# A change to a kernel

A Trainium2 kernel in Tile. Each change is traced through the code before it is run; then its result is given, and at the end why.

## The inputs

From the reference program:

~~~python
D_MODEL = 2048
BATCH = 1
SEQ = 512
DEPTH = 1
DIFF_HEADS = 8
DIFF_QK_DIM = 64
DIFF_V_DIM = 128
DIFF_WIDTH = DIFF_HEADS * DIFF_V_DIM
SSD_HEADS = 8
SSD_HEAD_DIM = 64
SSD_WIDTH = SSD_HEADS * SSD_HEAD_DIM
SSD_GROUPS = 2
SSD_STATE = 128
SSD_CONV = 4
SSD_CHUNK = 128
SSD_CONV_DIM = SSD_WIDTH + 2 * SSD_GROUPS * SSD_STATE
XATTN_HEADS = 4
XATTN_HEAD_DIM = 128
XATTN_WIDTH = XATTN_HEADS * XATTN_HEAD_DIM
MEM_LEN = 256
D_MIX = DIFF_WIDTH + SSD_WIDTH + XATTN_WIDTH
ROPE_THETA = 10000.0
Q_BLOCK = 128
NORM_EPS = 1e-6
IN_SPLITS = (
    2 * DIFF_HEADS * DIFF_QK_DIM,
    2 * DIFF_HEADS * DIFF_QK_DIM,
    DIFF_WIDTH,
    DIFF_WIDTH,
    SSD_WIDTH,
    SSD_CONV_DIM,
    SSD_HEADS,
    XATTN_WIDTH,
    XATTN_WIDTH,
)
D_IN = sum(IN_SPLITS)
kernel_name = 'hymba_diffattn_ssd_memxattn_layer'
~~~

The reference program's inputs, by name, type and shape:

~~~text
x: float32 [1, 512, 2048]
mem: float32 [1, 256, 2048]
positions: int32 [1, 512]
pre_norm_w: float32 [1, 2048]
w_in: float32 [1, 2048, 6664]
lambda_q1: float32 [1, 64]
lambda_k1: float32 [1, 64]
lambda_q2: float32 [1, 64]
lambda_k2: float32 [1, 64]
diff_subln_w: float32 [1, 128]
conv_w: float32 [1, 4, 1024]
conv_b: float32 [1, 1024]
dt_bias: float32 [1, 8]
a_log: float32 [1, 8]
d_skip: float32 [1, 8]
ssd_norm_w: float32 [1, 512]
mem_norm_w: float32 [1, 2048]
w_mem_kv: float32 [1, 2048, 1024]
w_out: float32 [1, 2048, 2048]
post_norm_w: float32 [1, 2048]
~~~

## The kernel

This version passes the check below. Parts that the changes do not touch are left out, as marked.

~~~python
import math
from contextlib import ExitStack
import numpy as np
import concourse.bass as bass
import concourse.tile as tile
from concourse import mybir
from concourse.masks import make_identity
from concourse._compat import with_exitstack
F32 = mybir.dt.float32
F32R = mybir.dt.float32r
BF16 = mybir.dt.bfloat16
I32 = mybir.dt.int32
# ... lines 13 to 16 left out
P = 128
D = 2048
S = 512
KT = D // P
NT = S // P
M = 256
# ... lines 23 to 25 left out
MAGIC = 12582912.0
C_DQ, C_DK, C_DV, C_DG, C_Z, C_XBC, C_DT, C_XQ, C_XG = (
    0, 1024, 2048, 3072, 4096, 4608, 5632, 5640, 6152)
CHUNK = 1056
def _digits(value, widths):
    from fractions import Fraction
    out, rest = [], Fraction(value)
    for w in widths:
        if rest == 0:
            out.append(0.0)
            continue
        e = math.floor(math.log2(float(abs(rest))))
        unit = Fraction(2) ** (e - w + 1)
        part = Fraction(math.floor(rest / unit)) * unit
        out.append(float(part))
        rest -= part
    return out
def _two_pi():
    from fractions import Fraction
    return 2 * Fraction(
        314159265358979323846264338327950288419716939937510582097494459230781640628620899,
# ... lines 47 to 53 stand in the diff
                 lambda_q1, lambda_k1, lambda_q2, lambda_k2, diff_subln_w, conv_w, conv_b,
                 dt_bias, a_log, d_skip, ssd_norm_w, mem_norm_w, w_mem_kv, w_out,
                 post_norm_w, rope_cols, out):
    nc = tc.nc
    x2, mem2, out2 = x[0], mem[0], out[0]
    const = ctx.enter_context(tc.tile_pool(name="const", bufs=1))
    big = ctx.enter_context(tc.tile_pool(name="big", bufs=32))
    wpool = ctx.enter_context(tc.tile_pool(name="wpool", bufs=2))
    small = ctx.enter_context(tc.tile_pool(name="small", bufs=4))
    psd = ctx.enter_context(tc.tile_pool(name="psd", bufs=4, space=PSUM))
    pss = ctx.enter_context(tc.tile_pool(name="pss", bufs=1, space=PSUM))
    def bank(tag, name):
        if tag == "d":
            return psd.tile([P, 512], F32, tag="d", name=name)
        return pss.tile([P, 512], F32, tag=tag, name=name, bufs=2 if tag == "sc" else 1)
    def ft(pool, shape, tag, name, bufs=None, dt=F32):
        kw = {} if bufs is None else {"bufs": bufs}
        return pool.tile(shape, dt, tag=tag, name=name, **kw)
    def mm3(ps, ah, al, bh, bl, start, stop):
        nc.tensor.matmul(ps, ah, bh, start=start, stop=False)
        nc.tensor.matmul(ps, ah, bl, start=False, stop=False)
# ... lines 75 to 101 stand in the diff
    nc.gpsimd.memset(cmask, 0.0)
    nc.gpsimd.affine_select(out=cmask, in_=cmask, pattern=[[-1, P]], compare_op=ALU.is_ge,
                            fill=NEG, base=0, channel_multiplier=1)
    cmaskT = const.tile([P, P], F32, name="cmaskT")
    nc.gpsimd.memset(cmaskT, 0.0)
    nc.gpsimd.affine_select(out=cmaskT, in_=cmaskT, pattern=[[1, P]], compare_op=ALU.is_ge,
                            fill=NEG, base=0, channel_multiplier=-1)
    tri = const.tile([P, P], F32, name="tri")
    nc.gpsimd.memset(tri, 1.0)
    nc.gpsimd.affine_select(out=tri, in_=tri, pattern=[[1, P]], compare_op=ALU.is_ge,
                            fill=0.0, base=0, channel_multiplier=-1)
    ones = const.tile([P, P], F32, name="ones")
    nc.gpsimd.memset(ones, 1.0)
    ones128 = const.tile([P, P], F32, name="ones128")
    nc.gpsimd.memset(ones128, 1.0 / 128)
    ones256 = const.tile([P, P], F32, name="ones256")
    nc.gpsimd.memset(ones256, 1.0 / 256)
    chunks = []
    def plan(w, col0, ncols, nkt, dt_cols=None):
        for k0 in range(0, KT, nkt):
            chunks.append((w, col0, ncols, nkt, k0, dt_cols))
# ... lines 123 to 132 stand in the diff
    for c in range(2):
        plan(w_in, C_XG + 256 * c, 256, 4)
    for p in range(4):
        if p:
            plan(w_in, C_DV + 256 * p, 256, 4)
        plan(w_in, C_DQ + 256 * p, 256, 4)
# ... lines 139 to 149 stand in the diff
            return
        state["load"] += 1
        w, col0, ncols, nkt, k0, dtc = chunks[i]
        n1 = ncols + (8 if dtc is not None else 0)
        raw = ft(wpool, [P, CHUNK], "raw", f"raw{i}", 3)
        rv = raw[:, :nkt * n1].rearrange("p (k c) -> p k c", k=nkt)
        if w is w_out:
            k0 = KORDER_OUT[k0]
        src = w[0, k0 * P:(k0 + nkt) * P, :].rearrange("(k p) c -> p k c", p=P)
        nc.sync.dma_start(rv[:, :, :ncols], src[:, :, col0:col0 + ncols])
        if dtc is not None:
            nc.sync.dma_start(rv[:, :, ncols:], src[:, :, dtc:dtc + 8])
        raws[i] = (raw, nkt, n1)
    def split_chunk():
        i = state["split"]
        if i >= len(chunks):
            return
# ... lines 167 to 175 stand in the diff
        i = state["use"]
        state["use"] += 1
        while state["load"] < min(len(chunks), i + 3):
            load_chunk()
        while state["split"] < min(len(chunks), i + 2):
            split_chunk()
        return pieces.pop(i)
    def dense_ws(xT, n, name):
        ps = [bank("d", f"{name}_{c}") for c in range(2)]
        for ch in range(4):
            hi, lo = fetch()
            for kk in range(4):
                kt = 4 * ch + kk
                xh, xl = xT[kt]
                for c in range(2):
                    cs = slice(c * P, (c + 1) * P)
                    mm3(ps[c][:, :n], hi[:, kk, cs], lo[:, kk, cs], xh, xl,
                        kt == 0, kt == KT - 1)
        return ps
    def dense_xs(xT, nt, n, nkt, name, tags="dddd", korder=None):
        ps = [bank(tags[t], f"{name}_{t}") for t in range(nt)]
        for ch in range(KT // nkt):
            hi, lo = fetch()
            for kk in range(nkt):
                i = nkt * ch + kk
                kt = korder[i] if korder else i
                xh, xl = xT[kt]
                for t in range(nt):
                    tsl = slice(t * P, (t + 1) * P)
                    mm3(ps[t][:, :n], xh[:, tsl], xl[:, tsl], hi[:, kk], lo[:, kk],
                        i == 0, i == KT - 1)
        return ps
    def neg2_rstd(y, t, v):
        nc.scalar.activation(t, v, AF.Ln, bias=epsc)
        nc.scalar.activation(y, t, AF.Exp, scale=-0.5)
# ... lines 211 to 224 stand in the diff
        y = ft(small, [P, 1], "rs", f"rs_{name}")
        t = ft(small, [P, 1], "rt", f"rt_{name}")
        neg2_rstd(y, t, ss)
        nc.vector.tensor_scalar(y, y, -0.5, None, ALU.mult)
        return y
    mem_rows = []
    for t in range(2):
        r = ft(st, [P, D], "rows", f"mem_rows{t}", 4)
        for h in range(2):
# ... lines 234 to 260 stand in the diff
    rbc_ps = bank("tr", "rbc_ps")
    for t in range(2):
# ... lines 263 to 284 stand in the diff
        for t in range(NT):
            nc.tensor.transpose(tp[:, t * P:(t + 1) * P], x_rows[t][:, kt * P:(kt + 1) * P], ident)
        hh = ft(big, [P, 512], "big", f"hTh{kt}", dt=F32R)
        hl = ft(big, [P, 512], "big", f"hTl{kt}", dt=F32R)
        nc.scalar.activation(hh, tp, AF.Copy, scale=vcol("pre", kt))
        nc.vector.scalar_tensor_tensor(hl, tp, vcol("pre", kt), hh.bitcast(F32),
                                       ALU.mult, ALU.subtract)
        hT.append((hh, hl))
    for c in range(2):
        ps = dense_ws(memT, M, f"mk{c}")
        for i in range(2):
            h = 2 * c + i
            tmp = ft(mkv, [P, M], "mktmp", f"mktmp{h}", 2)
# ... lines 298 to 314 stand in the diff
        for i in range(2):
            h = 2 * c + i
            qh, ql = qs[i]
            pTh = ft(xp, [P, 2, S], "pTh", f"pTh{h}", 1, F32R)
            pTl = ft(xp, [P, 2, S], "pTl", f"pTl{h}", 1, F32R)
            for qp in range(2):
                sc = bank("sc", f"xsc{h}{qp}")
                for j in range(2):
                    qsl = slice((2 * qp + j) * P, (2 * qp + j + 1) * P)
                    mm3(sc[:, j * M:(j + 1) * M], qh[:, qsl], ql[:, qsl], mk_hi[:, h], mk_lo[:, h],
                        True, True)
                nm = ft(small, [P, 2], "xnm", f"xnm{h}{qp}")
# ... lines 327 to 333 stand in the diff
                                         bias=nm[:, j:j + 1], scale=XSC, accum_out=ls[:, j:j + 1])
                rl = ft(small, [P, 2], "xrl", f"xrl{h}{qp}")
                nc.vector.reciprocal(rl, ls)
                for j in range(2):
                    nc.vector.tensor_scalar(pt[:, j], pt[:, j], rl[:, j:j + 1], None, ALU.mult)
                tp = bank("tr", f"xtr{h}{qp}").rearrange("p (b q) -> p b q", b=2)
# ... lines 340 to 344 left out
                nc.scalar.activation(pTh[:, :, qq], tp, AF.Copy)
                sub_hi(pTl[:, :, qq], tp, pTh[:, :, qq])
            po = bank("av", f"xav{h}")
            for b in range(2):
                vs = slice(h * P, (h + 1) * P)
                mm3(po, mv_hi[:, b, vs], mv_lo[:, b, vs], pTh[:, b], pTl[:, b], b == 0, b == 1)
# ... lines 351 to 364 stand in the diff
    dsk = d_skip[0].rearrange("(i two) -> two i", two=2)
    for e in range(2):
        nc.scalar.dma_start(sml[e * 64:(e + 1) * 64, 16:20], dsk[e].partition_broadcast(64))
# ... lines 368 to 388 stand in the diff
    nc.vector.tensor_scalar(s1, ax, 2.0, None, ALU.add)
    nc.vector.reciprocal(s1, s1)
    nc.vector.tensor_tensor(s1, s1, ax, ALU.mult)
    nc.vector.tensor_tensor(s2, s1, s1, ALU.mult)
    nc.vector.tensor_scalar(pp, s2, 1.0 / 15, None, ALU.mult)
    for kk in (13, 11, 9, 7, 5, 3):
# ... lines 395 to 400 left out
    cp = bank("sc", "cum_ps")
    nc.tensor.matmul(cp[:, 0:32], tri, adt.rearrange("p c h -> p (c h)"), start=True, stop=True)
    nc.tensor.matmul(cp[:, 32:64], ones, adt.rearrange("p c h -> p (c h)"), start=True, stop=True)
    nc.vector.tensor_copy(acs.rearrange("p c h -> p (c h)"), cp[:, 0:32])
    nc.vector.tensor_copy(alast.rearrange("p c h -> p (c h)"), cp[:, 32:64])
# ... lines 406 to 411 stand in the diff
    for c in range(NT):
        nc.tensor.transpose(tp[:8, c * P:(c + 1) * P], acs[:, c], ident)
    nc.vector.tensor_copy(act[0:8], tp[:8])
    sub_hi(act[32:40], tp[:8], act[0:8])
    sel = ft(sp, [64, 8, P], "sel", "sel", dt=F32R)
    sel2 = ft(sp, [64, 4, 2, 64], "sel2", "sel2", dt=F32R)
    for b in range(2):
        rs = slice(32 * b, 32 * b + 32)
        idb = ident[rs, 32 * b:32 * b + 8]
# ... lines 421 to 428 stand in the diff
            acc = ft(slots_p, [P, S], f"s{b}", f"conv{b}")
            nc.scalar.activation(acc, ps[i], AF.Identity, bias=vcol("cb", b),
                                 scale=vcol("cw", 3 * 8 + b))
            for j in range(1, 4):
                nc.vector.scalar_tensor_tensor(acc[:, j:], ps[i][:, :S - j],
# ... lines 434 to 569 stand in the diff
        for part in TWO_PI_PARTS:
            V.scalar_tensor_tensor(ang, t1, -part, ang, ALU.mult, ALU.add)
    reduce_angle()
    V.scalar_tensor_tensor(ang, turn, float(_two_pi()), ang, ALU.mult, ALU.add)
# ... lines 574 to 585 stand in the diff
    nc.vector.tensor_tensor(lt[:, 0:2], lt[:, 0:2], lt[:, 2:4], ALU.mult)
    nc.vector.tensor_reduce(lam[:, 0:2], lt[:, 0:2], AX.X, ALU.add)
    nc.scalar.activation(lam[:, 0:2], lam[:, 0:2], AF.Exp)
    nc.vector.scalar_tensor_tensor(lam[:, 2:3], lam[:, 1:2], LAMBDA_INIT, lam[:, 0:1],
                                   ALU.subtract, ALU.subtract)
# ... lines 591 to 607 stand in the diff
        sw = ft(ap, [P, S], "sw", f"sw_{kind}{h}", 2)
        for b in range(4):
            nc.sync.dma_start(sw[32 * b:32 * b + 32], raw[32 * (b ^ 1):32 * (b ^ 1) + 32])
        nc.gpsimd.tensor_tensor(raw, raw, cosT, ALU.mult)
        nc.gpsimd.tensor_tensor(sw, sw, sinT, ALU.mult)
        nc.vector.tensor_tensor(raw, raw, sw, ALU.add)
        hi = ft(ap, [P, S], kind + "h", f"{kind}h{h}", 2, F32R)
        lo = ft(ap, [P, S], kind + "l", f"{kind}l{h}", 2, F32R)
# ... lines 616 to 618 left out
    DSC = 64 ** -0.5
    do = []
    def head(h, q, k, v):
        qh, ql = q
        kh, kl = k
        vh, vl = v
# ... lines 625 to 627 left out
        for i in range(NT):
            w = (i + 1) * P
            qs = slice(i * P, w)
            sc = [bank("sc", f"sc{h}{i}{c}") for c in range(2)]
            nm = ft(small, [P, 2], "nm", f"nm{h}{i}")
# ... lines 633 to 640 left out
            for c in range(2):
                nc.scalar.activation(pc[c][:, :w], sc[c][:, :w], AF.Exp, bias=nm[:, c:c + 1],
                                     scale=DSC, accum_out=ls[:, c:c + 1])
# ... lines 644 to 649 left out
            tp = bank("tr", f"atr{h}{i}").rearrange("p (j q) -> p j q", j=NT)
# ... lines 651 to 653 left out
            sub_hi(aTl[:, :i + 1, qs], tp[:, :i + 1], aTh[:, :i + 1, qs])
        po = bank("av", f"av{h}")
        for j in range(NT):
            qs = slice(j * P, S)
            mm3(po[:, qs], vh[:, j, vs], vl[:, j, vs], aTh[:, j, qs], aTl[:, j, qs],
                j == 0, j == NT - 1)
        osb = ft(ap, [P, S], "osb", f"osb{h}", 1)
        osq = ft(ap, [P, S], "osq", f"osq{h}", 1)
        nc.scalar.activation(osb, po, AF.Copy)
        nc.scalar.activation(osq, po, AF.Square)
        mp = bank("av", f"oms{h}")
        nc.tensor.matmul(mp, ones128, osq, start=True, stop=True)
        ry = ft(ap, [P, S], "ory", f"ory{h}", 1)
        neg2_rstd(ry, osq, mp)
        o = ft(slots_p, [P, S], f"s{h}", f"do{h}")
        nc.vector.scalar_tensor_tensor(o, osb, subc, ry, ALU.mult, ALU.mult)
        do.append(o)
    for p in range(4):
        if p:
            ps = dense_xs(hT, NT, 256, 4, f"v{p}")
            v_pair[p] = evac_v(ps, str(p))
        psq = dense_ws(hT, S, f"q{p}")
        q = [rope(psq[i], "q", 2 * p + i) for i in range(2)]
        psk = dense_ws(hT, S, f"k{p}")
        k = [rope(psk[i], "k", 2 * p + i) for i in range(2)]
        for i in range(2):
            head(2 * p + i, q[i], k[i], v_pair[p])
# ... lines 681 to 695 stand in the diff
    for kt in KORDER_OUT:
        src = (do + zs + xo)[kt]
        mh = ft(big, [P, 512], "big", f"mxh{kt}", dt=F32R)
        ml = ft(big, [P, 512], "big", f"mxl{kt}", dt=F32R)
        nc.scalar.activation(mh, src, AF.Copy)
# ... lines 701 to 719 stand in the diff
        tt = ft(small, [P, 1], "rt", f"ort{t}")
        neg2_rstd(y, tt, ss)
        nc.vector.tensor_scalar(y, y, -0.5, None, ALU.mult)
        for c in range(4):
            cs = slice(c * 512, (c + 1) * 512)
# ... lines 725 to 732 stand in the diff
def _rope_cols():
    inv = (np.float32(1.0) / (np.float32(10000.0) ** (
        np.arange(0, 64, 2, dtype=np.float32) / np.float32(64)))).astype(np.float32)
    cols = np.empty((P, 2), np.float32)
    cols[:, 0] = np.tile(inv, 4)
    cols[:, 1] = np.tile(np.repeat(np.array([-1.0, 1.0], np.float32), 32), 2)
    return cols
def kernel(**inputs):
# ... lines 741 to 744 left out
    for name in _INS + ['rope_cols']:
        a = np.ascontiguousarray(inputs[name] if name in inputs else _rope_cols())
        arrays[f"in_{name}_dram"] = a
# ... lines 748 to 754 stand in the diff
~~~

## The check

Each version is built for the chip and then run in the instruction-level simulator with its race detector on. The run must end, and the outputs must be finite and agree with the reference within bounds. A version can fail by a data race, a semaphore race, a deadlock, NaN or inf, wrong values, a read of memory that it has not written, or a refusal by the build. The simulator fills memory that was never written with NaN and refuses most reads of bytes that still belong to an earlier tile. Tile gives a tile its slot at its first write; tiles of one tag take their slots in the order in which the code first writes them, while other ready work may be reordered; a deadlock over slots is found when the kernel is built. The race detector takes semaphore waits and drains, with what follows from them, as order. Queue order serves between TensorE's matmuls and transposes, except in the row-tile case below; on another engine it does not order a compute instruction's write after an earlier compute instruction's read, whatever the distance. It also counts as data races, when nothing orders them, two engines on one PSUM bank and 32-partition quadrant, reads included; two matmuls from different row tiles of one tiling mode into one bank and quadrant; and two Pool instructions in which different Q7 cores both read or both write the same 16 partitions, the cores being counted from each operand's start partition. A wait on an engine's compute instruction covers its earlier compute instructions. Most reads of SBUF or PSUM bytes last written under another tensor's name are refused, padding included.

## Change 1, to the kernel above

~~~diff
--- before.py
+++ after.py
@@ -47,7 +47,7 @@
         10 ** 80)
 TWO_PI_PARTS = _digits(_two_pi(), [10, 10, 10, 24])
 _inv = 65536 / _two_pi()
-TURN_PARTS = _digits(_inv - math.floor(_inv), [8, 8, 8, 8, 8, 8])
+TURN_PARTS = _digits(_inv - math.floor(_inv), [9, 9, 9, 9, 9])
 INV_TWO_PI = float(1 / _two_pi())
 @with_exitstack
 def hymba_kernel(ctx: ExitStack, tc: tile.TileContext, x, mem, positions, pre_norm_w, w_in,
@@ -75,27 +75,33 @@
         nc.tensor.matmul(ps, al, bh, start=False, stop=stop)
     def sub_hi(lo, src, hi):
         nc.vector.tensor_tensor(lo, src, hi.bitcast(F32), ALU.subtract)
+    nc.scalar.preload_act_table_set("natural_log_exp_and_others")
     ident = const.tile([P, P], F32, name="ident")
     make_identity(nc, ident)
-    vec_rows = const.tile([77, P], F32, name="vec_rows")
-    vrow = {}
-    r0 = 0
-    for nm, ap, n in (("mem", mem_norm_w, 16), ("pre", pre_norm_w, 16), ("cw", conv_w, 32),
-                      ("cb", conv_b, 8), ("sn", ssd_norm_w, 4), ("sub", diff_subln_w, 1)):
-        src = ap[0]
-        if len(src.shape) == 2:
-            src = src.rearrange("j (k p) -> (j k) p", p=P)
-        else:
-            src = src.rearrange("(k p) -> k p", p=P)
-        nc.scalar.dma_start(vec_rows[r0:r0 + n], src)
-        vrow[nm] = r0
-        r0 += n
-    vps = bank("tr", "vps")
-    nc.tensor.transpose(vps[:, :77], vec_rows, ident[:77, :77])
-    vec = const.tile([P, 77], F32, name="vec")
-    nc.vector.tensor_copy(vec, vps[:, :77])
+    def load_cols(name, items):
+        rows = sum(n for _, _, n in items)
+        stg = const.tile([rows, P], F32, name=name + "_rows")
+        cols = const.tile([P, rows], F32, name=name)
+        r0 = 0
+        for nm, src, n in items:
+            src = src[0]
+            if len(src.shape) == 2:
+                src = src.rearrange("j (k p) -> (j k) p", p=P)
+            else:
+                src = src.rearrange("(k p) -> k p", p=P)
+            nc.scalar.dma_start(stg[r0:r0 + n], src)
+            for i in range(n):
+                vcols[nm, i] = cols[:, r0 + i:r0 + i + 1]
+            r0 += n
+        def finish():
+            ps = bank("tr", name + "_ps")
+            nc.tensor.transpose(ps[:, :rows], stg, ident[:rows, :rows])
+            nc.vector.tensor_copy(cols, ps[:, :rows])
+        return finish
+    vcols = {}
     def vcol(nm, i):
-        return vec[:, vrow[nm] + i:vrow[nm] + i + 1]
+        return vcols[nm, i]
+    fin_mem = load_cols("vmem", [("mem", mem_norm_w, 16)])
     epsc = const.tile([P, 1], F32, name="epsc")
     nc.gpsimd.memset(epsc, EPS)
     cmask = const.tile([P, P], F32, name="cmask")
@@ -123,10 +129,11 @@
     plan(w_mem_kv, 512, 512, 2)
     plan(w_mem_kv, 0, 256, 4)
     plan(w_mem_kv, 256, 256, 4)
+    N_POOL = len(chunks)
     for c in range(2):
         plan(w_in, C_XQ + 256 * c, 256, 4)
     plan(w_in, C_DV, 256, 4, C_DT)
-    for c in range(4):
+    for c in (2, 3, 0, 1):
         plan(w_in, C_XBC + 256 * c, 256, 4)
     for c in range(2):
         plan(w_in, C_Z + 256 * c, 256, 4)
@@ -139,11 +146,13 @@
         plan(w_in, C_DK + 256 * p, 256, 4)
     for p in range(4):
         plan(w_in, C_DG + 256 * p, 256, 4)
-    for c in range(4):
-        plan(w_out, 512 * c, 512, 2)
     KORDER_OUT = list(range(8, 16)) + list(range(0, 8))
+    OUT_BLOCKS = ((0, 512), (512, 512), (1024, 512), (1536, 256), (1792, 256))
+    for col0, ncols in OUT_BLOCKS:
+        plan(w_out, col0, ncols, 1024 // ncols)
     state = {"load": 0, "split": 0, "use": 0}
     raws, pieces = {}, {}
+    last_chunks = {}
     def load_chunk():
         i = state["load"]
         if i >= len(chunks):
@@ -167,9 +176,17 @@
         state["split"] += 1
         raw, nkt, n1 = raws.pop(i)
         n = nkt * n1
-        hi = ft(wpool, [P, CHUNK], "whi", f"whi{i}", dt=F32R)
-        lo = ft(wpool, [P, CHUNK], "wlo", f"wlo{i}", dt=F32R)
-        nc.scalar.activation(hi[:, :n], raw[:, :n], AF.Copy)
+        if i >= len(chunks) - 4:
+            pool = last_chunks["pool"]
+            hi = ft(pool, [P, 1024], f"lwh{i}", f"whi{i}", dt=F32R)
+            lo = ft(pool, [P, 1024], f"lwl{i}", f"wlo{i}", dt=F32R)
+        else:
+            hi = ft(wpool, [P, CHUNK], "whi", f"whi{i}", dt=F32R)
+            lo = ft(wpool, [P, CHUNK], "wlo", f"wlo{i}", dt=F32R)
+        if i < N_POOL:
+            nc.gpsimd.tensor_scalar(hi[:, :n], raw[:, :n], 1.0, 1.0, ALU.mult, ALU.mult)
+        else:
+            nc.scalar.activation(hi[:, :n], raw[:, :n], AF.Copy)
         sub_hi(lo[:, :n], raw[:, :n], hi[:, :n])
         pieces[i] = tuple(t[:, :n].rearrange("p (k c) -> p k c", k=nkt) for t in (hi, lo))
     def fetch():
@@ -211,14 +228,19 @@
         nc.vector.tensor_tensor(t, y, y, ALU.mult)
         nc.vector.scalar_tensor_tensor(t, v, EPS, t, ALU.add, ALU.mult)
         nc.vector.scalar_tensor_tensor(y, t, 3.0, y, ALU.subtract, ALU.mult)
-    right = tc
-    slots = tc.tile_pool(name="slots", bufs=1, side="right")
-    slots_p = slots.__enter__()
-    mkv_cm = tc.tile_pool(name="mkv", bufs=1, side="right")
-    mkv = mkv_cm.__enter__()
-    st_cm = tc.tile_pool(name="stage", bufs=1, side="right")
-    st = st_cm.__enter__()
-    def row_rstd(src, name, post_scale):
+    open_pools = []
+    def push(name):
+        cm = tc.tile_pool(name=name, bufs=1, side="right")
+        open_pools.append(cm)
+        return cm.__enter__()
+    def pop():
+        open_pools.pop().__exit__(None, None, None)
+    slots_p = push("slots")
+    tab = push("tab")
+    vp = push("vp")
+    mkv = push("mkv")
+    st = push("stage")
+    def row_rstd(src, name):
         junk = ft(st, [P, D], "junk", f"junk_{name}", 1, BF16)
         ss = ft(small, [P, 1], "ss", f"ss_{name}")
         nc.scalar.activation(junk, src, AF.Square, scale=1.0 / math.sqrt(D), accum_out=ss)
@@ -234,27 +256,39 @@
             nc.sync.dma_start(r[:, h * 1024:(h + 1) * 1024],
                               mem2[t * P:(t + 1) * P, h * 1024:(h + 1) * 1024])
         mem_rows.append(r)
+        load_chunk()
     load_chunk()
-    load_chunk()
-    load_chunk()
+    fin_mem()
+    fin_rest = load_cols("vrest", [("pre", pre_norm_w, 16), ("cw", conv_w, 32),
+                                   ("cb", conv_b, 8), ("sn", ssd_norm_w, 4),
+                                   ("sub", diff_subln_w, 1)])
     memT = []
     for kp in range(KT // 2):
         tp = bank("sc", f"mtp{kp}")
-        for kk in range(2):
-            kt = 2 * kp + kk
-            for t in range(2):
+        for t in range(2):
+            for kk in range(2):
+                kt = 2 * kp + kk
                 nc.tensor.transpose(tp[:, kk * 256 + t * P:kk * 256 + (t + 1) * P],
                                     mem_rows[t][:, kt * P:(kt + 1) * P], ident)
         for kk in range(2):
             kt = 2 * kp + kk
-            tag = "s%d" % kt
-            mt = ft(slots_p, [P, 2, 256], tag, f"memT{kt}", dt=F32R)
+            mt = ft(slots_p, [P, 2, 256], f"s{kt}", f"memT{kt}", dt=F32R)
             src = tp[:, kk * 256:(kk + 1) * 256]
             nc.scalar.activation(mt[:, 0], src, AF.Copy, scale=vcol("mem", kt))
             nc.vector.scalar_tensor_tensor(mt[:, 1], src, vcol("mem", kt),
                                            mt[:, 0].bitcast(F32), ALU.mult, ALU.subtract)
             memT.append((mt[:, 0], mt[:, 1]))
-    mem_rs = [row_rstd(mem_rows[t], f"mem{t}", None) for t in range(2)]
+    fin_rest()
+    mv_hi = ft(mkv, [P, 2, 512], "mvh", "mv_hi", dt=F32R)
+    mv_lo = ft(mkv, [P, 2, 512], "mvl", "mv_lo", dt=F32R)
+    mk_hi = ft(mkv, [P, 4, M], "mkh", "mk_hi", dt=F32R)
+    mk_lo = ft(mkv, [P, 4, M], "mkl", "mk_lo", dt=F32R)
+    ps = dense_xs(memT, 2, 512, 2, "mv")
+    mem_rs = [row_rstd(mem_rows[t], f"mem{t}") for t in range(2)]
+    for t in range(2):
+        nc.scalar.activation(mv_hi[:, t], ps[t], AF.Copy, scale=mem_rs[t])
+        nc.vector.scalar_tensor_tensor(mv_lo[:, t], ps[t], mem_rs[t], mv_hi[:, t].bitcast(F32),
+                                       ALU.mult, ALU.subtract)
     diag = ft(mkv, [P, 2, P], "diag", "diag")
     for t in range(2):
         nc.vector.tensor_scalar(diag[:, t], ident, mem_rs[t], None, ALU.mult)
@@ -263,22 +297,13 @@
         nc.tensor.matmul(rbc_ps[:, t * P:(t + 1) * P], ones, diag[:, t], start=True, stop=True)
     rbc = ft(mkv, [P, M], "rbc", "rbc")
     nc.vector.tensor_copy(rbc, rbc_ps[:, :M])
-    mv_hi = ft(mkv, [P, 2, 512], "mvh", "mv_hi", dt=F32R)
-    mv_lo = ft(mkv, [P, 2, 512], "mvl", "mv_lo", dt=F32R)
-    mk_hi = ft(mkv, [P, 4, M], "mkh", "mk_hi", dt=F32R)
-    mk_lo = ft(mkv, [P, 4, M], "mkl", "mk_lo", dt=F32R)
-    ps = dense_xs(memT, 2, 512, 2, "mv")
-    for t in range(2):
-        nc.scalar.activation(mv_hi[:, t], ps[t], AF.Copy, scale=mem_rs[t])
-        nc.vector.scalar_tensor_tensor(mv_lo[:, t], ps[t], mem_rs[t], mv_hi[:, t].bitcast(F32),
-                                       ALU.mult, ALU.subtract)
     hT = []
     x_rows = []
     for t in range(NT):
         r = ft(st, [P, D], "rows", f"x_rows{t}", 4)
         nc.sync.dma_start(r, x2[t * P:(t + 1) * P, :])
-        rs = row_rstd(r, f"x{t}", None)
-        nc.vector.tensor_scalar(r, r, rs, None, ALU.mult)
+        rs = row_rstd(r, f"x{t}")
+        nc.gpsimd.tensor_scalar(r, r, rs, 1.0, ALU.mult, ALU.mult)
         x_rows.append(r)
     for kt in range(KT):
         tp = bank("sc", f"xtp{kt}")
@@ -298,17 +323,16 @@
             nc.vector.tensor_tensor(tmp, ps[i][:, :M], rbc, ALU.mult)
             nc.scalar.activation(mk_hi[:, h], tmp, AF.Copy)
             sub_hi(mk_lo[:, h], tmp, mk_hi[:, h])
-    st_cm.__exit__(None, None, None)
-    xp_cm = tc.tile_pool(name="xp", bufs=2, side="right")
-    xp = xp_cm.__enter__()
+    pop()
+    xp = push("xp")
     xo = []
     XSC = 128 ** -0.5
     for c in range(2):
         ps = dense_ws(hT, S, f"xq{c}")
         qs = []
         for i in range(2):
-            qh = ft(xp, [P, S], "xqh", f"xqh{c}{i}", dt=F32R)
-            ql = ft(xp, [P, S], "xql", f"xql{c}{i}", dt=F32R)
+            qh = ft(xp, [P, S], "xqh", f"xqh{c}{i}", 2, F32R)
+            ql = ft(xp, [P, S], "xql", f"xql{c}{i}", 2, F32R)
             nc.scalar.activation(qh, ps[i], AF.Copy)
             sub_hi(ql, ps[i], qh)
             qs.append((qh, ql))
@@ -327,7 +351,7 @@
                 nc.vector.tensor_reduce(nm, sc.rearrange("p (j m) -> p j m", j=2), AX.X, ALU.max,
                                         negate=True)
                 nc.vector.tensor_scalar(nm, nm, XSC, None, ALU.mult)
-                pt = ft(xp, [P, 2, M], "xpt", f"xpt{h}{qp}")
+                pt = ft(xp, [P, 2, M], "xpt", f"xpt{h}{qp}", 2)
                 ls = ft(small, [P, 2], "xls", f"xls{h}{qp}")
                 for j in range(2):
                     nc.scalar.activation(pt[:, j], sc[:, j * M:(j + 1) * M], AF.Exp,
@@ -351,14 +375,6 @@
             o = ft(slots_p, [P, S], f"s{12 + h}", f"xo{h}")
             nc.scalar.activation(o, po, AF.Copy)
             xo.append(o)
-    xp_cm.__exit__(None, None, None)
-    mkv_cm.__exit__(None, None, None)
-    vp_cm = tc.tile_pool(name="vp", bufs=2, side="right")
-    vp = vp_cm.__enter__()
-    tab_cm = tc.tile_pool(name="tab", bufs=1, side="right")
-    tab = tab_cm.__enter__()
-    sp_cm = tc.tile_pool(name="sp", bufs=1, side="right")
-    sp = sp_cm.__enter__()
     sml = const.tile([P, 32], F32, name="sml")
     nc.scalar.dma_start(sml[:, 0:8], dt_bias[0].partition_broadcast(P))
     nc.scalar.dma_start(sml[:, 8:16], a_log[0].partition_broadcast(P))
@@ -368,21 +384,21 @@
     nc.scalar.activation(sml[:, 20:28], sml[:, 8:16], AF.Exp)
     nc.vector.tensor_scalar(sml[:, 20:28], sml[:, 20:28], -1.0, None, ALU.mult)
     def evac_v(ps, name):
-        vh = ft(vp, [P, NT, 256], "vh", f"vh{name}", dt=F32R)
-        vl = ft(vp, [P, NT, 256], "vl", f"vl{name}", dt=F32R)
+        vh = ft(vp, [P, NT, 256], "vh", f"vh{name}", 2, F32R)
+        vl = ft(vp, [P, NT, 256], "vl", f"vl{name}", 2, F32R)
         for t in range(NT):
             nc.scalar.activation(vh[:, t], ps[t][:, :256], AF.Copy)
             sub_hi(vl[:, t], ps[t][:, :256], vh[:, t])
         return vh, vl
     ps = dense_xs(hT, NT, 264, 4, "v0")
-    dtx = ft(sp, [P, NT, 8], "dtx", "dtx")
+    def s32(tag):
+        return const.tile([P, NT, 8], F32, name=tag)
+    dtx, ax, s1, s2, pp, dt_t, adt, acs, alast, dte, cdec = (
+        s32(t) for t in ("dtx", "ax", "s1", "s2", "pp", "dt", "adt", "acs", "alast", "dte",
+                         "cdec"))
     for t in range(NT):
         nc.vector.tensor_tensor(dtx[:, t], ps[t][:, 256:264], sml[:, 0:8], ALU.add)
     v_pair = {0: evac_v(ps, "0")}
-    def s32(tag):
-        return ft(sp, [P, NT, 8], tag, tag)
-    ax, s1, s2, pp, dt_t, adt, acs, alast, dte, cdec = (
-        s32(t) for t in ("ax", "s1", "s2", "pp", "dt", "adt", "acs", "alast", "dte", "cdec"))
     nc.vector.tensor_scalar(ax, dtx, -1.0, None, ALU.mult)
     nc.vector.tensor_tensor(ax, ax, dtx, ALU.max)
     nc.scalar.activation(ax, ax, AF.Exp, scale=-1.0)
@@ -406,6 +422,9 @@
     nc.vector.tensor_tensor(dte, alast, acs, ALU.subtract)
     nc.scalar.activation(dte, dte, AF.Exp)
     nc.scalar.activation(cdec, alast, AF.Exp)
+    pop()
+    pop()
+    sp = push("sp")
     act = ft(sp, [64, S], "act", "act", dt=F32R)
     nc.vector.memset(act.bitcast(F32), 0.0)
     tp = bank("tr", "acs_tp")
@@ -421,8 +440,8 @@
         nc.vector.tensor_copy(sel[rs], idb.unsqueeze(2).broadcast_to([32, 8, P]))
         nc.vector.tensor_copy(sel2[rs].rearrange("k i e d -> k (i e) d"),
                               idb.unsqueeze(2).broadcast_to([32, 8, 64]))
-    conv = []
-    for c in range(4):
+    conv = {}
+    def conv_section(c):
         ps = dense_ws(hT, S, f"xbc{c}")
         for i in range(2):
             b = 2 * c + i
@@ -434,136 +453,137 @@
                                                vcol("cw", (3 - j) * 8 + b), acc[:, j:],
                                                ALU.mult, ALU.add)
             nc.scalar.activation(acc, acc, AF.Silu)
-            conv.append(acc)
-    xs, bm, cm = conv[0:4], conv[4:6], conv[6:8]
-    X, X2, BT, ST = [], [], [], []
-    hb = [P, 8, 64]
-    for c in range(NT):
-        cs = slice(c * P, (c + 1) * P)
-        tp = bank("tr", f"x_tp{c}")
-        for i in range(4):
-            nc.tensor.transpose(tp[:, i * P:(i + 1) * P], xs[i][:, cs], ident)
-        xc = ft(sp, [P, 512], "X", f"X{c}", 4)
-        nc.vector.tensor_tensor(xc.rearrange("p (h d) -> p h d", h=8),
-                                tp.rearrange("p (h d) -> p h d", h=8),
-                                dt_t[:, c].unsqueeze(2).broadcast_to(hb), ALU.mult)
-        X.append(xc)
-        if c == NT - 1:
-            break
-        x2c = ft(sp, [P, 512], "X2", f"X2{c}", 1)
-        nc.vector.tensor_tensor(x2c.rearrange("p (h d) -> p h d", h=8),
-                                xc.rearrange("p (h d) -> p h d", h=8),
-                                dte[:, c].unsqueeze(2).broadcast_to(hb), ALU.mult)
-        tp = bank("tr", f"b_tp{c}")
-        for g in range(2):
-            nc.tensor.transpose(tp[:, g * P:(g + 1) * P], bm[g][:, cs], ident)
-        bt = ft(sp, [P, 256], "BT", f"BT{c}", 1)
-        nc.scalar.activation(bt, tp[:, :256], AF.Copy)
-        sps = bank("av", f"st_ps{c}")
-        for g in range(2):
-            nc.tensor.matmul(sps[:, g * 256:(g + 1) * 256], bt[:, g * P:(g + 1) * P],
-                             x2c[:, g * 256:(g + 1) * 256], start=True, stop=True)
-        stc = ft(sp, [P, 512], "ST", f"ST{c}", 3)
-        if c == 0:
-            nc.scalar.activation(stc, sps, AF.Copy)
-        else:
-            nc.vector.tensor_tensor(stc.rearrange("p (h d) -> p h d", h=8),
-                                    ST[-1].rearrange("p (h d) -> p h d", h=8),
-                                    cdec[:, c].unsqueeze(2).broadcast_to(hb), ALU.mult)
-            nc.vector.tensor_tensor(stc, stc, sps, ALU.add)
-        ST.append(stc)
-    zs = []
-    for c in range(2):
-        ps = dense_ws(hT, S, f"z{c}")
-        for i in range(2):
-            zt = ft(slots_p, [P, S], f"s{8 + 2 * c + i}", f"z{c}{i}")
-            nc.scalar.activation(zt, ps[i], AF.Silu)
-            zs.append(zt)
-    for g in range(2):
+            conv[b] = acc
+    def decay_mats(h, gt):
+        ap_ = bank("sc", f"abc{h}")
+        nc.tensor.matmul(ap_, sel[:, h], act, start=True, stop=True)
+        dm = ft(sp, [P, S], "dm", f"dm{h}", 4)
+        for c in range(NT):
+            cs = slice(c * P, (c + 1) * P)
+            nc.vector.scalar_tensor_tensor(dm[:, cs], ap_[:, cs], acs[:, c, h:h + 1],
+                                           cmaskT, ALU.subtract, ALU.add)
+        nc.scalar.activation(dm, dm, AF.Exp)
+        nc.vector.tensor_tensor(dm, dm, gt, ALU.mult)
+        return dm
+    conv_section(2)
+    conv_section(3)
+    bm, cm = (conv[4], conv[5]), (conv[6], conv[7])
+    hb = [P, 4, 64]
+    def v3(t):
+        return t.rearrange("p (h d) -> p h d", d=64)
+    def ssd_group(g):
         gp = bank("tr", f"g_ps{g}")
         for c in range(NT):
             cs = slice(c * P, (c + 1) * P)
             nc.tensor.matmul(gp[:, cs], bm[g][:, cs], cm[g][:, cs], start=True, stop=True)
         gt = ft(sp, [P, S], "G", f"G{g}", 1)
         nc.scalar.activation(gt, gp, AF.Copy)
-        ys = []
-        msp = None
+        dms = {h: decay_mats(h, gt) for h in range(4 * g, 4 * g + 4)}
+        btp = bank("tr", f"b_tp{g}")
+        for c in range(NT - 1):
+            nc.tensor.transpose(btp[:, c * P:(c + 1) * P], bm[g][:, c * P:(c + 1) * P], ident)
+        bt = ft(sp, [P, 384], "BT", f"BT{g}", 1)
+        nc.scalar.activation(bt, btp[:, :384], AF.Copy)
+        conv_section(g)
+        xs = [conv[2 * g], conv[2 * g + 1]]
+        gh = slice(4 * g, 4 * g + 4)
+        X, ST = [], []
+        for c in range(NT):
+            cs = slice(c * P, (c + 1) * P)
+            tp = bank("tr", f"x_tp{g}{c}")
+            for i in range(2):
+                nc.tensor.transpose(tp[:, i * P:(i + 1) * P], xs[i][:, cs], ident)
+            xc = ft(sp, [P, 256], "X", f"X{g}{c}", 4)
+            nc.vector.tensor_tensor(v3(xc), v3(tp[:, :256]),
+                                    dt_t[:, c, gh].unsqueeze(2).broadcast_to(hb), ALU.mult)
+            X.append(xc)
+            if c == NT - 1:
+                break
+            x2c = ft(sp, [P, 256], "X2", f"X2{g}{c}", 2)
+            nc.vector.tensor_tensor(v3(x2c), v3(xc),
+                                    dte[:, c, gh].unsqueeze(2).broadcast_to(hb), ALU.mult)
+            sps = bank("av", f"st_ps{g}{c}")
+            nc.tensor.matmul(sps[:, :256], bt[:, cs], x2c, start=True, stop=True)
+            stc = ft(sp, [P, 256], "ST", f"ST{g}{c}", 3)
+            if c == 0:
+                nc.scalar.activation(stc, sps[:, :256], AF.Copy)
+            else:
+                nc.vector.tensor_tensor(v3(stc), v3(ST[-1]),
+                                        cdec[:, c, gh].unsqueeze(2).broadcast_to(hb), ALU.mult)
+                nc.vector.tensor_tensor(stc, stc, sps[:, :256], ALU.add)
+            ST.append(stc)
         for ip in range(2):
             i = 2 * g + ip
             yp = bank("av", f"y_ps{i}")
             for e in range(2):
                 h = 2 * i + e
-                ap_ = bank("sc", f"abc{h}")
-                nc.tensor.matmul(ap_, sel[:, h], act, start=True, stop=True)
-                dm = ft(sp, [P, S], "dm", f"dm{h}", 2)
                 for c in range(NT):
                     cs = slice(c * P, (c + 1) * P)
-                    nc.vector.scalar_tensor_tensor(dm[:, cs], ap_[:, cs], acs[:, c, h:h + 1],
-                                                   cmaskT, ALU.subtract, ALU.add)
-                nc.scalar.activation(dm, dm, AF.Exp)
-                nc.vector.tensor_tensor(dm, dm, gt, ALU.mult)
-                for c in range(NT):
-                    cs = slice(c * P, (c + 1) * P)
-                    nc.tensor.matmul(yp[e * 64:(e + 1) * 64, cs], X[c][:, h * 64:(h + 1) * 64],
-                                     dm[:, cs], start=True, stop=True)
+                    nc.tensor.matmul(yp[e * 64:(e + 1) * 64, cs],
+                                     X[c][:, (2 * ip + e) * 64:(2 * ip + e + 1) * 64],
+                                     dms[h][:, cs], start=True, stop=True)
             ep = bank("sc", f"e_ps{i}")
             nc.tensor.matmul(ep, sel2[:, i].rearrange("k e d -> k (e d)"), act, start=True,
                              stop=True)
-            et = ft(sp, [P, S], "E", f"E{i}", 1)
+            et = ft(sp, [P, S], "E", f"E{i}", 2)
             nc.scalar.activation(et, ep, AF.Exp)
-            yt = ft(sp, [P, S], "Y", f"Y{i}", 2)
-            nc.vector.scalar_tensor_tensor(yt, xs[i], sml[:, 16 + i:17 + i], yp, ALU.mult, ALU.add)
+            yt = xs[ip]
+            nc.vector.scalar_tensor_tensor(yt, yt, sml[:, 16 + i:17 + i], yp, ALU.mult, ALU.add)
             op = bank("sc", f"yo_ps{i}")
             for c in range(1, NT):
                 cs = slice(c * P, (c + 1) * P)
-                nc.tensor.matmul(op[:, cs], ST[c - 1][:, i * P:(i + 1) * P], cm[g][:, cs],
+                nc.tensor.matmul(op[:, cs], ST[c - 1][:, ip * P:(ip + 1) * P], cm[g][:, cs],
                                  start=True, stop=True)
             nc.vector.tensor_tensor(et[:, P:], et[:, P:], op[:, P:], ALU.mult)
-            nc.vector.tensor_tensor(yt[:, P:], yt[:, P:], et[:, P:], ALU.add)
-            nc.vector.tensor_tensor(yt, yt, zs[i], ALU.mult)
-            ys.append(yt)
+            nc.gpsimd.tensor_tensor(yt[:, P:], yt[:, P:], et[:, P:], ALU.add)
+    for g in range(2):
+        ssd_group(g)
+    zs = []
+    for g in range(2):
+        ps = dense_ws(hT, S, f"z{g}")
+        for i in range(2):
+            zt = ft(slots_p, [P, S], f"s{8 + 2 * g + i}", f"z{g}{i}")
+            nc.scalar.activation(zt, ps[i], AF.Silu)
+            zs.append(zt)
         msp = bank("tr", f"ms_ps{g}")
         for ip in range(2):
+            i = 2 * g + ip
+            nc.vector.tensor_tensor(zs[i], conv[i], zs[i], ALU.mult)
             sq = ft(sp, [P, S], "sq", f"sq{g}{ip}", 2)
-            nc.scalar.activation(sq, ys[ip], AF.Square)
+            nc.scalar.activation(sq, zs[i], AF.Square)
             nc.tensor.matmul(msp, ones256, sq, start=ip == 0, stop=ip == 1)
         ry = ft(sp, [P, S], "ry", f"ry{g}", 1)
         rt = ft(sp, [P, S], "rt", f"rt{g}", 1)
         neg2_rstd(ry, rt, msp)
         for ip in range(2):
             i = 2 * g + ip
-            nc.vector.tensor_scalar(ys[ip], ys[ip], vcol("sn", i), -0.5, ALU.mult, ALU.mult)
-            nc.vector.tensor_tensor(zs[i], ys[ip], ry, ALU.mult)
-    sp_cm.__exit__(None, None, None)
+            nc.vector.tensor_scalar(zs[i], zs[i], vcol("sn", i), -0.5, ALU.mult, ALU.mult)
+            nc.vector.tensor_tensor(zs[i], zs[i], ry, ALU.mult)
     rc = const.tile([P, 2], F32, name="rc")
     nc.scalar.dma_start(rc, rope_cols)
     cosT = ft(tab, [P, S], "cosT", "cosT")
     sinT = ft(tab, [P, S], "sinT", "sinT")
-    rope_cm = tc.tile_pool(name="rope", bufs=1, side="right")
-    rp = rope_cm.__enter__()
-    posi = ft(rp, [P, S], "posi", "posi", dt=I32)
-    nc.scalar.dma_start(posi, positions[0].partition_broadcast(P))
-    ang, big_a, t1, t2, turn = (ft(rp, [P, S], t, t) for t in ("ang", "biga", "t1", "t2", "turn"))
+    posi = ft(sp, [P, P], "posi", "posi", dt=I32)
+    for t in range(NT):
+        nc.scalar.dma_start(posi[32 * t:32 * t + 32],
+                            positions[0, t * P:(t + 1) * P].partition_broadcast(32))
+    ang, big_a, t1, t2, turn = (ft(sp, [P, P], t, t) for t in ("ang", "biga", "t1", "t2", "turn"))
     V = nc.vector
     V.tensor_copy(ang, posi)
     V.tensor_scalar(ang, ang, rc[:, 0:1], None, ALU.mult)
     V.tensor_scalar(big_a, ang, 2.0 ** -16, MAGIC, ALU.mult, ALU.add)
     V.tensor_scalar(big_a, big_a, MAGIC, None, ALU.subtract)
     V.scalar_tensor_tensor(ang, big_a, -65536.0, ang, ALU.mult, ALU.add)
-    def frac_add(first, part):
+    for n, part in enumerate(TURN_PARTS):
         V.tensor_scalar(t1, big_a, part, None, ALU.mult)
         V.tensor_scalar(t2, t1, MAGIC, None, ALU.add)
-        V.tensor_scalar(t2, t2, MAGIC, None, ALU.subtract)
-        if first:
-            V.tensor_tensor(turn, t1, t2, ALU.subtract)
+        V.scalar_tensor_tensor(t1, t2, MAGIC, t1, ALU.subtract, ALU.subtract)
+        if n == 0:
+            V.tensor_copy(turn, t1)
         else:
-            V.tensor_tensor(t1, t1, t2, ALU.subtract)
             V.tensor_tensor(turn, turn, t1, ALU.add)
-    for n, part in enumerate(TURN_PARTS):
-        frac_add(n == 0, part)
     V.tensor_scalar(t2, turn, MAGIC, None, ALU.add)
-    V.tensor_scalar(t2, t2, MAGIC, None, ALU.subtract)
-    V.tensor_tensor(turn, turn, t2, ALU.subtract)
+    V.scalar_tensor_tensor(turn, t2, MAGIC, turn, ALU.subtract, ALU.subtract)
     def reduce_angle():
         V.tensor_scalar(t1, ang, INV_TWO_PI, MAGIC, ALU.mult, ALU.add)
         V.tensor_scalar(t1, t1, MAGIC, None, ALU.subtract)
@@ -574,12 +594,20 @@
     reduce_angle()
     PI = float(np.float32(math.pi))
     V.tensor_scalar(ang, ang, PI, -PI, ALU.min, ALU.max)
-    nc.scalar.activation(sinT, ang, AF.Sin, scale=rc[:, 1:2])
+    nc.scalar.activation(t2, ang, AF.Sin)
     V.tensor_scalar(t1, ang, -1.0, None, ALU.mult)
+    nc.scalar.activation(turn, t1, AF.Sin)
     V.tensor_tensor(ang, ang, t1, ALU.max)
     V.tensor_scalar(ang, ang, -1.0, math.pi / 2, ALU.mult, ALU.add)
-    nc.scalar.activation(cosT, ang, AF.Sin)
-    lt = ft(rp, [P, 4, 64], "lt", "lt")
+    nc.scalar.activation(ang, ang, AF.Sin)
+    for t in range(NT):
+        for b in range(4):
+            src = slice(32 * t, 32 * t + 32)
+            dst = slice(32 * b, 32 * b + 32)
+            ts = slice(t * P, (t + 1) * P)
+            nc.gpsimd.dma_start(cosT[dst, ts], ang[src])
+            nc.gpsimd.dma_start(sinT[dst, ts], (t2 if b % 2 else turn)[src])
+    lt = ft(sp, [P, 4, 64], "lt", "lt")
     for i, l in enumerate((lambda_q1, lambda_q2, lambda_k1, lambda_k2)):
         nc.scalar.dma_start(lt[:, i], l[0].partition_broadcast(P))
     lam = const.tile([P, 4], F32, name="lam")
@@ -591,17 +619,14 @@
     nlam = lam[:, 2:3]
     subc = const.tile([P, 1], F32, name="subc")
     nc.vector.tensor_scalar(subc, vcol("sub", 0), 1.0 - LAMBDA_INIT, -0.5, ALU.mult, ALU.mult)
-    rope_cm.__exit__(None, None, None)
-    gpool_cm = tc.tile_pool(name="gpool", bufs=1, side="right")
-    gpool = gpool_cm.__enter__()
     for c in range(2):
         ps = dense_ws(hT, S, f"xg{c}")
         for i in range(2):
-            gt = ft(gpool, [P, S], "gate", f"xgate{c}{i}", 2)
+            gt = ft(sp, [P, S], "E", f"xgate{c}{i}", 2)
             nc.scalar.activation(gt, ps[i], AF.Silu)
             nc.gpsimd.tensor_tensor(xo[2 * c + i], xo[2 * c + i], gt, ALU.mult)
-    ap_cm = tc.tile_pool(name="ap", bufs=1, side="right")
-    ap = ap_cm.__enter__()
+    pop()
+    ap = push("ap")
     def rope(psb, kind, h):
         raw = ft(ap, [P, S], "raw", f"raw_{kind}{h}", 2)
         nc.scalar.activation(raw, psb, AF.Copy)
@@ -681,15 +706,13 @@
     for p in range(4):
         ps = dense_ws(hT, S, f"dg{p}")
         for i in range(2):
-            gt = ft(gpool, [P, S], "gate", f"dgate{p}{i}", 2)
+            gt = ft(ap, [P, S], "raw", f"dgate{p}{i}", 2)
             nc.scalar.activation(gt, ps[i], AF.Silu)
             nc.gpsimd.tensor_tensor(do[2 * p + i], do[2 * p + i], gt, ALU.mult)
-    ap_cm.__exit__(None, None, None)
-    gpool_cm.__exit__(None, None, None)
-    tab_cm.__exit__(None, None, None)
-    vp_cm.__exit__(None, None, None)
-    ep_cm = tc.tile_pool(name="ep", bufs=1, side="right")
-    ep = ep_cm.__enter__()
+    for _ in range(3):
+        pop()
+    ep = push("ep")
+    last_chunks["pool"] = ep
     pw = ft(ep, [P, D], "pw", "pw")
     nc.scalar.dma_start(pw, post_norm_w[0].partition_broadcast(P))
     mixed = [None] * KT
@@ -701,19 +724,33 @@
         sub_hi(ml, src, mh)
         mixed[kt] = (mh, ml)
     oacc = [ft(ep, [P, D], f"oacc{t}", f"oacc{t}") for t in range(NT)]
-    ssq = const.tile([P, NT, 4], F32, name="ssq")
+    ssq = const.tile([P, NT, 5], F32, name="ssq")
+    def evac_out(ps, t, c):
+        col0, ncols = OUT_BLOCKS[c]
+        cs = slice(col0, col0 + ncols)
+        jk = ft(ep, [P, 512], "jk", f"jk{c}{t}", 2, BF16)
+        nc.scalar.activation(jk[:, :ncols], ps[:, :ncols], AF.Square, scale=1.0 / math.sqrt(D),
+                             accum_out=ssq[:, t, c:c + 1])
+        nc.vector.tensor_tensor(oacc[t][:, cs], ps[:, :ncols], pw[:, cs], ALU.mult)
+    side = ("sc", "sc", "tr", "av")
     for c in range(4):
-        cs = slice(c * 512, (c + 1) * 512)
-        ps = dense_xs(mixed, NT, 512, 2, f"wo{c}", "dddd" if c % 2 == 0 else
-                      ("sc", "sc", "tr", "av"), KORDER_OUT)
+        col0, ncols = OUT_BLOCKS[c]
+        ps = dense_xs(mixed, NT, ncols, 1024 // ncols, f"wo{c}", side if c % 2 else "dddd",
+                      KORDER_OUT)
         for t in range(NT):
-            jk = ft(ep, [P, 512], "jk", f"jk{c}{t}", 2, BF16)
-            nc.scalar.activation(jk, ps[t], AF.Square, scale=1.0 / math.sqrt(D),
-                                 accum_out=ssq[:, t, c:c + 1])
-            nc.vector.tensor_tensor(oacc[t][:, cs], ps[t], pw[:, cs], ALU.mult)
+            evac_out(ps[t], t, c)
+    wl = [fetch() for _ in range(4)]
     for t in range(NT):
         xr = ft(ep, [P, D], "xr", f"xr{t}", 2)
         nc.scalar.dma_start(xr, x2[t * P:(t + 1) * P, :])
+        ps = bank("d", f"wo4_{t}")
+        tsl = slice(t * P, (t + 1) * P)
+        for i in range(KT):
+            xh, xl = mixed[KORDER_OUT[i]]
+            hi, lo = wl[i // 4]
+            mm3(ps[:, :256], xh[:, tsl], xl[:, tsl], hi[:, i % 4], lo[:, i % 4],
+                i == 0, i == KT - 1)
+        evac_out(ps, t, 4)
         ss = ft(small, [P, 1], "ss", f"oss{t}")
         nc.vector.tensor_reduce(ss, ssq[:, t], AX.X, ALU.add)
         y = ft(small, [P, 1], "rs", f"ors{t}")
@@ -725,8 +762,8 @@
             nc.vector.scalar_tensor_tensor(oacc[t][:, cs], oacc[t][:, cs], y, xr[:, cs],
                                            ALU.mult, ALU.add)
             nc.sync.dma_start(out2[t * P:(t + 1) * P, cs], oacc[t][:, cs])
-    ep_cm.__exit__(None, None, None)
-    slots.__exit__(None, None, None)
+    while open_pools:
+        pop()
 _INS = ['x', 'mem', 'positions', 'pre_norm_w', 'w_in', 'lambda_q1', 'lambda_k1', 'lambda_q2',
         'lambda_k2', 'diff_subln_w', 'conv_w', 'conv_b', 'dt_bias', 'a_log', 'd_skip',
         'ssd_norm_w', 'mem_norm_w', 'w_mem_kv', 'w_out', 'post_norm_w']
@@ -748,7 +785,7 @@
         args.append(nc.dram_tensor(f"in_{name}_dram", a.shape, mybir.dt.from_np(a.dtype),
                                    kind="ExternalInput").ap())
     args.append(nc.dram_tensor("out_0_dram", (1, S, D), F32, kind="ExternalOutput").ap())
-    with tile.TileContext(nc) as tc:
+    with tile.TileContext(nc, schedule_with_timeline_sim=True) as tc:
         hymba_kernel(tc, *args)
     r = _run(nc, [arrays], core_ids=[0])
     return r.results[0]["out_0_dram"]
~~~

### Trace

1. The diff, hunk by hunk.
 - `TURN_PARTS`: five 9-bit digits replace six 8-bit ones.
 - An ACT table preload is added. `load_cols` makes const `vmem` and `vrest` instead of `vec`, each transposed through a "tr" bank.
 - Chunk order: XBC as (2,3,0,1); w_out as three 512 blocks and two 256 blocks. The last four chunks go to tags `lwh{i}`, `lwl{i}` in `ep`. Pool makes `hi` for early chunks.
 - Pool stack: slots, tab, vp, mkv, stage; then xp, sp, ap, ep. The eleven [P,4,8] tiles move to const.
 - SSD is done per group, with new shapes for X, X2, BT and ST and more buffers for dm and E. z comes after it.
 - Rope tables are computed on [P,128] and spread by Pool DMAs. Gates reuse tags "E" and "raw".
 - The output loop gains a fifth block, `wl`, and a five-column `ssq`.

2. Does the digit loop flip a sign? `V.scalar_tensor_tensor(t1, t2, MAGIC, t1, ALU.subtract, ALU.subtract)` gives round(t1) - t1, the negated fraction. Five of these sum to -F. The last one, `(t2 - MAGIC) - turn`, gives F - round(F). The second negation restores the sign.

3. Are the tables laid out correctly? Rows 32t..32t+31 of `ang` hold positions 128t..128t+127, and `rc[:, 0]` repeats 32 frequencies four times. The copies send `ang[src]` to all four 32-row blocks at columns `ts`. For sin, `(t2 if b % 2 else turn)` gives +sin for odd b and sin(-ang) for even b, matching the -1, +1 column. `t2` and `turn` are filled before `ang` is overwritten. All 16 block copies per table cover [128,512].

4. Is a column read before it exists? `vcol("mem", kt)` is first used after `fin_mem()`, `vcol("pre", kt)` after `fin_rest()`. Row counts are 16 and 16+32+8+4+1 = 61, and every `stg` row is loaded before `nc.tensor.transpose(ps[:, :rows], stg, ...)`. Tile sees the write and the read on the same tile.

5. Does the chunk plan match use? After the pool chunks come XQ, V0, XBC 2,3,0,1, Z, XG. The code calls `xq`, `v0`, `conv_section(2)`, `(3)`, then 0 and 1 inside `ssd_group`, then `z{g}`, then `xg`. Every shape agrees. For w_out, 512 columns give nkt 2 and eight fetches; 256 give nkt 4 and four fetches. A group of four k-tiles never crosses the step from 15 to 0 in `KORDER_OUT`.

6. SSD slots. `dm` has four buffers and group 0 writes dm0..dm3, all read in the `ip` loops. Group 1 takes dm4..dm7 after those reads. X holds four per group and ST three per group. X2 has two and each is read at once. conv 4..7 sit in s4..s7 and conv 0..3 in s0..s3; memT in those slots was last read by the mk products. `yt = xs[ip]` is in place, and its transposes into X come earlier, which Tile orders. Then `conv[i]` feeds `zs[i]`. The head slices use `(2 * ip + e) * 64`, below 256. The arithmetic is unchanged.

7. Norm and output. `zs` is squared, scaled by -0.5·sn, then multiplied by the -2·rstd value, as before. `ssq` columns 0..3 are filled in the block loop and column 4 by `evac_out(ps, t, 4)` before the reduce of that t. Every column has a writer.

8. New Pool operands: `nc.gpsimd.tensor_scalar` reads and writes SBUF only, as does the in-place `yt[:, P:]` add. The Trainium skill page on GPSIMD forbids PSUM; no operand here lies there.

9. Are pops in order? Open: slots, tab, vp, mkv, stage. One pop takes stage; xp is pushed. Two pops take xp and mkv; sp is pushed. One pop takes sp; ap is pushed. Three pops take ap, vp, tab; ep is pushed. `last_chunks["pool"] = ep` is set before the last four splits, which start during `wo3`. The stack order holds.

10. Does SBUF hold the peaks? The left pools stay open throughout. `big`: 32 × 2048 = 65536. `wpool`: 3 × 4224 + 2 × 4224 + 2 × 4224 = 29568. Const, padded to 32 bytes: nine 512-byte tiles 4608, `vmem` 64, `vrest` 256, `epsc` 32, `sml` 128, eleven × 128 = 1408, `rc`, `lam`, `subc` 96, `ssq` 96, giving 6688. `small`: about nine tags × 4 × 32 = 1152. Left total: 102944 bytes.

11. Stage phase, right side: slots 16 × 2048 = 32768; tab 4096; vp 2 × 2 × 4096 = 16384; mkv 4 × 4096 + 1024 + 1024 + 2048 = 20480; stage 4 × 8192 + 4096 = 36864. Sum 110592. With the left side: 213536. The Trainium skill's SBUF page puts usable space at about 208 KiB (212992) after the 16 KiB descriptor scratch. This is about half a KiB over, but it depends on small-tile padding and hidden tags, so it alone decides nothing.

12. The ep phase, right side: slots is still open, 32768. `pw` is 8192. `oacc` is 4 × 8192 = 32768. `jk` is 2 × 1024 = 2048. `xr` is 2 × 8192 = 16384. The new `ft(pool, [P, 1024], f"lwh{i}", ...)` and `lwl{i}` carry the chunk index in the tag, so four chunks give eight separate slots of 4096: 32768. Sum of ep: 92160; right total: 124928. Even without const and small, 65536 + 29568 + 124928 = 220032, which is about 7,000 above the roughly 208 KiB. With them it is 227872, which is 14880 above.

13. Can something free that space? `slots` is popped only in `while open_pools`, after the output loop. `big` holds all 32 `mixed` pieces, and `wpool` is entered on `ctx`. The former ep was 59392 without the lw tiles, so it fit by about 18 KB with today's left side. The new Pool-queue `dma_start` calls need the descriptor scratch, so the carve-out cannot be argued away. Only the full 224 KiB (229376) would hold the total.

14. Weighing. Values, signs, chunk order and slot reuse close. The `ep` pool overruns the usable partition by about 14.5 KiB on any schedule, met at build time, before any run. The uncertainty is the builder's exact limit, since 222.5 KiB would fit under 224. The forecast is that the build refuses for lack of SBUF space.

Verdict before the run: the build refuses it (chance of passing: 33 in 100).

### Result

The version was refused by the build.

~~~text
ValueError: Not enough space for pool "stage" with 36 kb per partition, max_allocated=0 in MemoryType.SB. There was 35.3125 kb per partition left
  Pool allocated at kernel.py:235
  line 789, in kernel: hymba_kernel(tc, *args)
~~~

## Trying a fix

Step 11 found the "stage" shortage: 36 kb wanted, 35.3125 left, so 704 bytes missing; one `mktmp` buffer gives 1024. Step 12 found the larger one in `ep`, about 15040 bytes against a 208 KiB limit; four `lwh`/`lwl` tiles fewer give 16384, since `whi` and `wlo` have two slots free then.

~~~diff
--- before.py
+++ after.py
@@ -177,5 +177,5 @@
         raw, nkt, n1 = raws.pop(i)
         n = nkt * n1
-        if i >= len(chunks) - 4:
+        if i >= len(chunks) - 2:
             pool = last_chunks["pool"]
             hi = ft(pool, [P, 1024], f"lwh{i}", f"whi{i}", dt=F32R)
@@ -320,5 +320,5 @@
         for i in range(2):
             h = 2 * c + i
-            tmp = ft(mkv, [P, M], "mktmp", f"mktmp{h}", 2)
+            tmp = ft(mkv, [P, M], "mktmp", f"mktmp{h}", 1)
             nc.vector.tensor_tensor(tmp, ps[i][:, :M], rbc, ALU.mult)
             nc.scalar.activation(mk_hi[:, h], tmp, AF.Copy)
~~~

`stage` then finds 36.3125 kb, and the ep phase ends about 1344 bytes under 208 KiB. The first two of the last four chunks take `whi` and `wlo` slots freed by matmuls of `wo3`; no later tile wants them, so all four stay live without deadlock. Likewise each `mktmp` is read before the next one. The ap phase loses `gpool`, more than const gained. What remains is a second fault the build hid, such as Pool writing float32r. Chance of passing: 77 in 100.

The patched version passed the check.

The pass confirms that both pools now fit, though neither hunk was run alone, and the patched version was not run on a chip. The patch cures the fault for the check. It gives up the second `mktmp` buffer and puts two of the last four chunks back in `wpool`. Of "about 15040 bytes" credited to step 12: that step says 14880; the message's figure leads to 15040. The risk named for Pool writing float32r did not appear.

## Why change 1 failed

A pool must fit in what the pools open at its push leave, and the message states this for one pool only. The earlier kernel kept to it by opening `vp` and `tab` after `st_cm.__exit__` and `mkv_cm.__exit__`, so they were never open together with the stage rows. `const` was also 1952 bytes smaller.

The same rule governs `ep`, where `slots` is the only other pool open on the right. The earlier `ep` had no tiles for weight pieces.

On a chip. The build refuses this version, so no program exists and nothing reaches a chip.

The trace in hindsight. The kind of failure was foreseen, but the trace decided at steps 12 to 14 on `ep`, while the message names "stage".

Step 11 added up the right pools and came within 160 bytes, at 544 over, yet said "it alone decides nothing". It decides the result; the true excess is 704.

Step 14's "The `ep` pool overruns" is not what is met first. That second fault is real by arithmetic, though no run shows it alone: 36160 + 40960 = 77120 bytes with only `slots` open on the right, against 92160, so 15040 short. In the patched version four `lwh` and `lwl` tiles are left and `ep` needs 75776.

Step 10's "about nine tags" rested partly on lines left out. The doubt about 224 KiB is settled: with that limit stage would have fitted.

To carry over. When a change opens pools earlier or gives a pool more tiles, add up in bytes every pool open at each push in program order, and treat the first overrun as deciding even when it is under 1 KiB.
